# A change to a kernel

A Trainium2 kernel in Tile for eight cores. Each change is traced through the code before it is run; then its result is given, and at the end why.

## The reference

~~~python
import jax, jax.numpy as jnp
from jax import lax
import numpy as np
D_MODEL = 1024
BATCH = 1
SEQ = 1024
DEPTH = 1
HEAD_DIM = 64
RET_HEADS = 8
DSA_HEADS = 8
RET_WIDTH = RET_HEADS * HEAD_DIM
DSA_WIDTH = DSA_HEADS * HEAD_DIM
MIX_WIDTH = RET_WIDTH + DSA_WIDTH
IDX_HEADS = 8
IDX_DIM = 64
TOPK_MAX = 256
RET_CHUNK = 128
Q_BLOCK = 128
D_FF = 2816
CONV_WIDTH = 3
ROPE_THETA = 10000.0
EPS = 1e-6
IN_SIZES = (RET_WIDTH, RET_WIDTH, RET_WIDTH, RET_WIDTH,
            DSA_WIDTH, HEAD_DIM, HEAD_DIM,
            IDX_HEADS * IDX_DIM, IDX_DIM, IDX_HEADS)
IN_WIDTH = 4 * RET_WIDTH + DSA_WIDTH + 2 * HEAD_DIM + IDX_HEADS * IDX_DIM + IDX_DIM + IDX_HEADS
kernel_name = "hymba_retention_dsa_convglu_sandwich"
def rms_norm(x, g):
    xf = x.astype(jnp.float32)
    y = xf * lax.rsqrt(jnp.mean(xf * xf, axis=-1, keepdims=True) + EPS)
    return (y * g.astype(jnp.float32)).astype(x.dtype)
def rope_tables(seq_len, dim):
    inv = ROPE_THETA ** (-jnp.arange(0, dim, 2, dtype=jnp.float32) / dim)
    ang = jnp.arange(seq_len, dtype=jnp.float32)[:, None] * inv[None, :]
    return jnp.cos(ang), jnp.sin(ang)
def apply_rope(x, cos, sin):
    shape = (cos.shape[0],) + (1,) * (x.ndim - 3) + (cos.shape[1],)
    c = cos.reshape(shape)
    s = sin.reshape(shape)
    xf = x.astype(jnp.float32)
    x1, x2 = jnp.split(xf, 2, axis=-1)
    return jnp.concatenate([x1 * c - x2 * s, x2 * c + x1 * s], axis=-1).astype(x.dtype)
def split_columns(p):
    pts, acc = [], 0
    for n in IN_SIZES[:-1]:
        acc += n
        pts.append(acc)
    return jnp.split(p, pts, axis=-1)
def retention(q, k, v, gate):
    B, S, H, d = q.shape
    C = RET_CHUNK
    N = S // C
    f32 = jnp.float32
    log_g = jnp.log(1.0 - 2.0 ** (-5.0 - jnp.arange(H, dtype=f32)))
    qf = q.astype(f32).reshape(B, N, C, H, d)
    kf = (k.astype(f32) * d ** -0.5).reshape(B, N, C, H, d)
    vf = v.astype(f32).reshape(B, N, C, H, d)
    pos = jnp.arange(C, dtype=f32)
    diff = pos[:, None] - pos[None, :]
    decay_in = jnp.where(diff >= 0, jnp.exp(log_g[:, None, None] * jnp.maximum(diff, 0.0)), 0.0)
    scores = jnp.einsum('bnchd,bnmhd->bnhcm', qf, kf) * decay_in[None, None]
    inner = jnp.einsum('bnhcm,bnmhd->bnchd', scores, vf)
    zeta = jnp.exp(log_g[:, None] * (C - 1.0 - pos)[None, :])
    chunk_state = jnp.einsum('bnmhk,hm,bnmhv->bnhkv', kf, zeta, vf)
    chunk_decay = jnp.exp(log_g * C)[None, :, None, None]
    def step(R, s):
        return chunk_decay * R + s, R
    _, prev = lax.scan(step, jnp.zeros((B, H, d, d), f32), jnp.moveaxis(chunk_state, 1, 0))
    prev = jnp.moveaxis(prev, 0, 1)
    xi = jnp.exp(log_g[:, None] * (pos + 1.0)[None, :])
    cross = jnp.einsum('bnchk,bnhkv,hc->bnchv', qf, prev, xi)
    o = (inner + cross).reshape(B, S, H, d)
    o = o * lax.rsqrt(jnp.mean(o * o, axis=-1, keepdims=True) + EPS)
    o = o * jax.nn.silu(gate.astype(f32).reshape(B, S, H, d))
    return o.reshape(B, S, H * d).astype(q.dtype)
def dsa_attention(q, k, v, qi, ki, wi):
    B, S, H, d = q.shape
    k_sel = min(TOPK_MAX, S // 4)
    NB = S // Q_BLOCK
    wi = wi * (IDX_HEADS ** -0.5 * IDX_DIM ** -0.5)
    def to_blocks(a):
        return jnp.moveaxis(a.reshape((B, NB, Q_BLOCK) + a.shape[2:]), 1, 0)
    key_pos = jnp.arange(S, dtype=jnp.int32)
    def block_fn(args):
        qb, qib, wib, blk = args
        t = blk * Q_BLOCK + jnp.arange(Q_BLOCK, dtype=jnp.int32)
        rel = jax.nn.relu(jnp.einsum('bthe,bse->bths', qib, ki))
        iscore = jnp.einsum('bths,bth->bts', rel, wib).astype(jnp.float32)
        causal = key_pos[None, :] <= t[:, None]
        iscore = jnp.where(causal[None], iscore, -jnp.inf)
        _, sel = lax.top_k(iscore, k_sel)
        valid = sel <= t[None, :, None]
        k_g = jax.vmap(lambda kb, ib: kb[ib])(k, sel)
        v_g = jax.vmap(lambda vb, ib: vb[ib])(v, sel)
        logits = jnp.einsum('bthd,btkd->bhtk', qb, k_g).astype(jnp.float32) * d ** -0.5
        logits = jnp.where(valid[:, None], logits, -1e30)
        p = jax.nn.softmax(logits, axis=-1).astype(v.dtype)
        return jnp.einsum('bhtk,btkd->bthd', p, v_g)
    out = lax.map(block_fn, (to_blocks(q), to_blocks(qi), to_blocks(wi),
                             jnp.arange(NB, dtype=jnp.int32)))
    return jnp.moveaxis(out, 0, 1).reshape(B, S, H * d)
def causal_dwconv(h, w, b):
    S = h.shape[1]
    hp = jnp.pad(h, ((0, 0), (CONV_WIDTH - 1, 0), (0, 0)))
    y = b
    for j in range(CONV_WIDTH):
        y = y + hp[:, j:j + S] * w[j]
    return y
def setup_float32(seed: int = 0) -> dict:
    key = jax.random.key(0)
    ks = jax.random.split(key, 11)
    f32 = jnp.float32
    nrm = lambda k, shape, scale: jax.random.normal(k, shape, f32) * scale
    gain = lambda k: 1.0 + 0.02 * jax.random.normal(k, (DEPTH, D_MODEL), f32)
    return {
        "x": jax.random.normal(ks[0], (BATCH, SEQ, D_MODEL), f32),
        "mix_norm_pre": gain(ks[1]),
        "mix_norm_post": gain(ks[2]),
        "w_in": nrm(ks[3], (DEPTH, D_MODEL, IN_WIDTH), D_MODEL ** -0.5),
        "w_out": nrm(ks[4], (DEPTH, MIX_WIDTH, D_MODEL), MIX_WIDTH ** -0.5),
        "ffn_norm_pre": gain(ks[5]),
        "ffn_norm_post": gain(ks[6]),
        "w_up": nrm(ks[7], (DEPTH, D_MODEL, 2 * D_FF), D_MODEL ** -0.5),
        "conv_w": nrm(ks[8], (DEPTH, CONV_WIDTH, 2 * D_FF), CONV_WIDTH ** -0.5),
        "conv_b": nrm(ks[9], (DEPTH, 2 * D_FF), 0.01),
        "w_down": nrm(ks[10], (DEPTH, D_FF, D_MODEL), D_FF ** -0.5),
    }
def reference_float32(x, mix_norm_pre, mix_norm_post, w_in, w_out, ffn_norm_pre, ffn_norm_post,
              w_up, conv_w, conv_b, w_down):
    B, S, _ = x.shape
    cos_h, sin_h = rope_tables(S, HEAD_DIM)
    cos_i, sin_i = rope_tables(S, IDX_DIM)
    h = x
    for l in range(DEPTH):
        hn = rms_norm(h, mix_norm_pre[l])
        proj = hn @ w_in[l]
        rq, rk, rv, rg, aq, ak, av, iq, ik, iw = split_columns(proj)
        rq = apply_rope(rq.reshape(B, S, RET_HEADS, HEAD_DIM), cos_h, sin_h)
        rk = apply_rope(rk.reshape(B, S, RET_HEADS, HEAD_DIM), cos_h, sin_h)
        rv = rv.reshape(B, S, RET_HEADS, HEAD_DIM)
        ret_out = retention(rq, rk, rv, rg)
        aq = apply_rope(aq.reshape(B, S, DSA_HEADS, HEAD_DIM), cos_h, sin_h)
        ak = apply_rope(ak, cos_h, sin_h)
        iq = apply_rope(iq.reshape(B, S, IDX_HEADS, IDX_DIM), cos_i, sin_i)
        ik = apply_rope(ik, cos_i, sin_i)
        att_out = dsa_attention(aq, ak, av, iq, ik, iw)
        mixed = jnp.concatenate([ret_out, att_out], axis=-1) @ w_out[l]
        h = h + rms_norm(mixed, mix_norm_post[l])
        hn = rms_norm(h, ffn_norm_pre[l])
        up = causal_dwconv(hn @ w_up[l], conv_w[l], conv_b[l])
        g, u = jnp.split(up, 2, axis=-1)
        ffn = (jax.nn.silu(g) * u) @ w_down[l]
        h = h + rms_norm(ffn, ffn_norm_post[l])
    return h
_drawn_inputs = setup_float32
def setup_float32(seed=0):
    import zlib
    import numpy as np
    out = dict(_drawn_inputs(seed))
    spreads = {}
    factors = {'mix_norm_post': 3.387, 'ffn_norm_pre': 3.242, 'ffn_norm_post': 4.76, 'conv_b': 6.842}
    for name, (base, spread) in spreads.items():
        noise = np.random.default_rng([zlib.crc32(name.encode()), seed]).standard_normal(out[name].shape)
        drawn = base * np.exp(spread * noise) if base else spread * noise
        out[name] = __import__('jax').numpy.asarray(drawn.astype(out[name].dtype))
    for name, factor in factors.items():
        out[name] = (out[name] * factor).astype(out[name].dtype)
    return out
def setup_inputs():
    return {k: jnp.asarray(v).astype(jnp.bfloat16) for k, v in setup_float32(0).items()}
def reference(**inputs):
    out = reference_float32(**{k: v.astype(jnp.float32) for k, v in inputs.items()})
    return jax.tree.map(lambda v: v.astype(jnp.bfloat16), out)
~~~

## The kernel

This version passes the check below. Parts that the changes do not touch are left out, as marked.

~~~python
import contextlib
import numpy as np
import ml_dtypes
import concourse.bass as bass
from concourse import mybir
from concourse.replica_groups import PhysicalAddress, get_dma_mask_from_physical, logical_to_physical_core_id
BF = mybir.dt.bfloat16
F16 = mybir.dt.float16
F32 = mybir.dt.float32
ALU = mybir.AluOpType
ACT = mybir.ActivationFunctionType
PSUM = bass.MemoryType.PSUM
GROUP = [list(range(8))]
ROUNDS = 7
HALF = -512.0
NEG = -1e30
# ... lines 17 to 27 stand in the diff
    inv = np.float32(10000.0) ** (-np.arange(0, 64, 2, dtype=np.float32) / np.float32(64))
    ang = np.arange(1024, dtype=np.float32)[:, None] * inv[None]
    lg = np.log(1.0 - 2.0 ** (-5.0 - np.arange(8, dtype=np.float64)))
    loc = np.arange(128, dtype=np.float64)
    p = np.arange(128)
    rows = np.zeros((1024, C_END), np.float32)
    for n in range(8):
        sl = slice(n * 128, (n + 1) * 128)
        t = 128 * (p // 16) + 16 * n + p % 16
        rows[sl, C_COS:C_COS + 32] = np.cos(ang[t])
        rows[sl, C_SIN:C_SIN + 32] = np.sin(ang[t])
        rows[sl, C_POS] = t
        rows[sl, C_BRK] = 1.0 / np.maximum(t + 1 - 255, 1.0)
        rows[sl, C_BRK + 1] = 1.0 / 256
        rows[sl, C_CAP] = np.where(t < 256, -5.5e4, 3e38)
        rows[sl, C_EI:C_EI + 16] = p[:, None] % 16 == np.arange(16)
        rows[sl, C_GS:C_GS + 8] = p[:, None] // 16 == np.arange(8)
        rows[sl, C_COC:C_COC + 32] = np.cos(ang[sl])
# ... lines 46 to 57 stand in the diff
            c = C_W + (s * ROUNDS + r) * 5
            rows[:, c:c + 3] = sign * w
            rows[:, c + 3] = -sign * w * (0.75 * i if r + 2 < ROUNDS else 0.5)
            if r + 1 == ROUNDS:
                rows[:, c:c + 4] = 2 * w, 0, 0, -2 * w
    return rows
def root_of(arm):
# ... lines 65 to 75 left out
def kernel(tc, ins, outs):
    nc = tc.nc
    out = outs[0]
    PE, V, A, G, S = nc.tensor, nc.vector, nc.scalar, nc.gpsimd, nc.sync
    tab_d = nc.inline_tensor(_tables(), name="rowtab")
    idh_d = nc.inline_tensor(np.eye(128, dtype=np.float16), name="identh")
    idb_d = nc.inline_tensor(np.eye(128).astype(ml_dtypes.bfloat16), name="identb")
    def after(inst, earlier, cls=mybir.DependencyClass.Sync):
# ... lines 84 to 94 left out
    ORD = {mybir.EngineType.PE, mybir.EngineType.Activation, mybir.EngineType.DVE, mybir.EngineType.SP, mybir.EngineType.Pool}
    with contextlib.ExitStack() as es:
        cst = es.enter_context(tc.tile_pool(name="cst", bufs=1))
        wk = es.enter_context(tc.tile_pool(name="wk", bufs=1))
        at_cm = tc.tile_pool(name="at", bufs=1)
        at = at_cm.__enter__()
        ps_cm = tc.tile_pool(name="ps", bufs=1, space=PSUM)
# ... lines 102 to 104 left out
        def big():
            return ps.tile([128, 1024], F32, name="big", tag="big", bufs=2)
        def sm(dt=F32):
            return ps.tile([128, 512] if dt == F32 else [128, 1024], dt, name="sm", tag="sm", bufs=4)
        A.preload_act_table_set("natural_log_exp_and_others")
        xc = at.tile([128, 1024], BF, name="xc")
        S.dma_start(out=xc[:], in_=ins["x"][0])
        xb = wk.tile([128, 1024], BF, name="xb")
# ... lines 113 to 120 left out
        gb = cst.tile([128, 4, 1024], BF, name="gb")
        A.dma_start(out=gb[:, 0], in_=ins["mix_norm_pre"][0:1, :].to_broadcast([128, 1024]))
        idh = cst.tile([128, 128], F16, name="idh")
        A.dma_start(out=idh[:], in_=idh_d[:, :])
        tab = cst.tile([128, C_END], F32, name="tab")
        S.dma_start(out=tab[:], in_=tab_d[bass.ds(pid * 128, 128), :])
        w_in = ins["w_in"][0].rearrange("(k p) c -> p k c", p=128)
        wi = wk.tile([128, 8, 3272], BF, name="wi", tag="wbig")
# ... lines 129 to 135 stand in the diff
        V.memset(eps6[:, 1:2], 1e-19)
        V.memset(eps6[:, 2:3], 0.01)
        fz = at.tile([128, 512], BF, name="fz")
        V.memset(fz[:], 0.0)
        iot = at.tile([128, 1024], F32, name="iot", tag="t4", bufs=3)
        G.iota(iot[:], [[1, 1024]], base=0, channel_multiplier=0, allow_small_or_imprecise_dtypes=True)
        iotp = at.tile([128, 128], F32, name="iotp")
        G.iota(iotp[:], [[1, 128]], base=0, channel_multiplier=-1, allow_small_or_imprecise_dtypes=True)
        def warm(n, lhs, rhs):
            f = sm()
            for _ in range(n):
                PE.matmul(f[:], lhs, rhs, start=True, stop=True)
        def rstd(ss, n, k, name):
            t = wk.tile([128, k], F32, name=name + "a")
            A.activation(t[:], ss, ACT.Ln, scale=1.0 / n, bias=eps6[:, 0:1])
            r = wk.tile([128, k], F32, name=name + "r")
            last = A.activation(r[:], t[:], ACT.Exp, scale=-0.5)
            return r, last
        def t4(src, k0):
            p = sm(F16)
            for k in range(4):
                PE.transpose(p[:, k * 128:(k + 1) * 128], src[:, (k0 + k) * 128:(k0 + k + 1) * 128], idh[:])
            return p[:, 0:512].rearrange("p (k r) -> p k r", k=4)
        warm(11, fz[:, 0:128], fz[:])
        junk = at.tile([128, 1024], BF, name="junk", tag="pr", bufs=2)
        ss0 = at.tile([128, 2], F32, name="ss0")
        A.activation(junk[:], xc[:], ACT.Square, accum_out=ss0[:, 0:1])
        xg = at.tile([128, 1024], F32, name="xg", tag="t4", bufs=3)
        V.tensor_tensor(xg[:], xc[:], gb[:, 0], ALU.mult)
        r0, _ = rstd(ss0[:, 0:1], 1024, 1, "r0")
        xs = at.tile([128, 1024], F16, name="xs", tag="t2b", bufs=2)
        hTc = at.tile([128, 8, 128], F16, name="hTc")
        for c in range(2):
            V.tensor_scalar(xs[:, c * 512:(c + 1) * 512], xg[:, c * 512:(c + 1) * 512], r0[:], None, ALU.mult)
        for c in range(2):
            V.tensor_copy(hTc[:, 4 * c:4 * c + 4, :], t4(xs, 4 * c))
        xg2 = at.tile([128, 1024], F32, name="xg2", tag="t4", bufs=3)
        G.tensor_tensor(xg2[:], xb[:], gb[:, 0], ALU.mult)
        A.activation(junk[:], xb[:], ACT.Square, accum_out=ss0[:, 1:2])
        r02, _ = rstd(ss0[:, 1:2], 1024, 1, "r02")
        xs2 = at.tile([128, 1024], F16, name="xs2", tag="t2b", bufs=2)
        hTs = at.tile([128, 8, 128], F16, name="hTs")
        warm(3, fz[:, 0:128], fz[:])
        def proj(dst, c0, n, h=None):
            h = hTs if h is None else h
            for k in range(8):
                PE.matmul(dst, h[:, k, :], wi[:, k, c0:c0 + n], start=(k == 0), stop=(k == 7))
        tabs = (tab[:, C_COS:C_COS + 32], tab[:, C_SIN:C_SIN + 32])
        tabc = (tab[:, C_COC:C_COC + 32], tab[:, C_SIC:C_SIC + 32])
        def rope_mul(E, src, H, name, tag, bufs, cs):
            t1 = at.tile([128, H, 2, 32], F32, name=name + "t1", tag=tag, bufs=bufs)
            t2 = at.tile([128, H, 2, 32], F32, name=name + "t2", tag=tag, bufs=bufs)
            for t, tb in ((t1, cs[0]), (t2, cs[1])):
                tb = tb.unsqueeze(1).unsqueeze(1) if len(tb.shape) == 2 else tb.unsqueeze(2)
                E.tensor_tensor(t[:], src, tb.to_broadcast([128, H, 2, 32]), ALU.mult)
            return t1[:], t2[:]
        def rope_add(E, dst, t12):
            t1, t2 = t12
            E.tensor_tensor(dst[:, :, 0:32], t1[:, :, 0], t2[:, :, 1], ALU.subtract)
            E.tensor_tensor(dst[:, :, 32:64], t1[:, :, 1], t2[:, :, 0], ALU.add)
        def halves(p):
# ... lines 197 to 204 stand in the diff
        for c in range(2):
            A.activation(xs2[:, c * 512:(c + 1) * 512], xg2[:, c * 512:(c + 1) * 512], ACT.Copy, scale=r02[:])
        ks2 = at.tile([128, 2, 64], F16, name="ks2")
        rope_add(V, ks2, rope_mul(V, halves(pk[:, 0:128]), 2, "kr", "t2k", 3, tabc))
        pay = at.tile([128, 192], F16, name="pay")
        A.copy(pay[:, 128:192], pk[:, 128:192])
        pkt = sm(F16)
        PE.transpose(pkt[:, 0:128], ks2[:].rearrange("p a b -> p (a b)"), idh[:])
        payw = A.copy(pay[:, 0:128], pkt[:, 0:128])
        for c in range(2):
            V.tensor_copy(hTs[:, 4 * c:4 * c + 4, :], t4(xs2, 4 * c))
        ev = at.tile([128, 8, 192], F16, name="ev")
        with tc.collective(replica_groups=GROUP, shared_outs=[ev[:]], sems=1) as cc:
            (recv,) = cc.sems
            inc = cc.remote_dma_broadcast_einops(ev[:], pay[:], remote_sem=recv, repeat="R p f -> S p R f")
            cc.wait_inc(recv, inc, acquire=[ev[:]])
        rtab = []
        for w, col in ((0, C_XI), (1, C_KAP)):
            cs = []
            for a in range(2):
                t = at.tile([128, 8, 32], F32, name=f"rtab{w}{a}")
                G.tensor_tensor(t[:], tabc[a].unsqueeze(1).to_broadcast([128, 8, 32]),
                                tab[:, col:col + 8].unsqueeze(2).to_broadcast([128, 8, 32]), ALU.mult)
                cs.append(t[:])
# ... lines 229 to 235 stand in the diff
        for k in range(0, 8, 2):
            bulk(wo[:, k:k + 2], w_out[:, k:k + 2])
        for i, nm in ((1, "mix_norm_post"), (2, "ffn_norm_pre"), (3, "ffn_norm_post")):
            bulk(gb[:, i], ins[nm][0:1, :].to_broadcast([128, 1024]))
        idb = cst.tile([128, 128], BF, name="idb")
        bulk(idb[:], idb_d[:, :])
        cA = cst.tile([88, 128], BF, name="cA")
        bulk(cA[0:44, :], ins["conv_b"][0].rearrange("(t p) -> t p", p=128))
        bulk(cA[44:88, :], ins["conv_w"][0, 2].rearrange("(t p) -> t p", p=128))
        cB = cst.tile([88, 128], BF, name="cB")
# ... lines 246 to 249 left out
        wus = [None] * NCH
        def load_up(ci, pool, behind=None):
            tgu = pool.tile([128, 2, 8, 256], BF, name=f"wu{ci}", tag=f"wu{ci}")
            for gu in range(2):
                c0 = 2816 * gu + ci * 256
                bulk(tgu[:, gu], w_up[:, :, c0:c0 + 256], behind=behind)
            wus[ci] = tgu
# ... lines 257 to 262 stand in the diff
                PE.transpose(p[:, j * 128:(j + 1) * 128], src[:, 2 * (j0 + j):2 * (j0 + j) + 2].rearrange("p a b -> p (a b)"), idh[:])
            return p[:, 0:256].rearrange("p (j r) -> p j r", j=2)
        def pe_t4(src):
            p = sm(F16)
            for j in range(4):
                PE.transpose(p[:, j * 128:(j + 1) * 128], src[:, 2 * j:2 * j + 2].rearrange("p a b -> p (a b)"), idh[:])
            return p[:, 0:512].rearrange("p (j r) -> p j r", j=4)
        piw = sm()
        proj(piw[:, 0:8], 3264, 8)
        iws = at.tile([128, 8], F32, name="iws")
        V.tensor_copy(iws[:], piw[:, 0:8])
        pq = []
        for c in range(2):
            pq.append(sm())
            proj(pq[c][:, 0:256], 2688 + 256 * c, 256)
        maskb = at.tile([128, 1024], BF, name="maskb", tag="mb")
        wmx = at.tile([128, 1], F32, name="wmx")
        V.tensor_reduce(wmx[:], iws[:], mybir.AxisListType.X, ALU.max, apply_absolute_value=True)
        V.tensor_scalar(wmx[:], wmx[:], 128.0, 1e-20, ALU.mult, ALU.add)
        V.reciprocal(wmx[:], wmx[:])
# ... lines 283 to 295 stand in the diff
                PE.transpose(p[0:64, h * 128:(h + 1) * 128], iqs[:, 4 * c + h], idh[:])
            (V.tensor_copy if c == 0 else A.copy)(iqT[0:64].rearrange("p g h i -> p h g i")[:, 4 * c:4 * c + 4],
                                                  p[0:64, 0:512].rearrange("p (h g i) -> p h g i", h=4, g=8))
        rqs = at.tile([128, 16, 64], F16, name="rqs")
        rv = at.tile([128, 8, 64], F16, name="rv")
        rg = at.tile([128, 512], F32, name="rg", tag="t2b", bufs=2)
# ... lines 302 to 308 stand in the diff
        of = at.tile([128, 8, 64], F32, name="of", tag="t2b", bufs=2)
        st = {}
        def project(c0, h=hTc):
            p = sm()
            proj(p[:], c0, 512, h)
            return p
        def side(w, p):
# ... lines 316 to 330 stand in the diff
            side(0, project(0))
        def step_aq():
            p = project(2048, hTs)
            rf = at.tile([128, 512], F32, name="rf", tag="rf", bufs=2)
            A.copy(rf[:], p[:])
            rope_add(G, aqs, rope_mul(G, halves(rf[:]), 8, "ar", "t2k", 3, tabs))
        def step_aqT(c):
            p = sm(F16)
            for h in range(4):
                PE.transpose(p[64:128, h * 128:(h + 1) * 128], aqs[:, 4 * c + h], idh[:])
            A.copy(aqT[64:128].rearrange("p g h i -> p h g i")[:, 4 * c:4 * c + 4],
                   p[64:128, 0:512].rearrange("p (h g i) -> p h g i", h=4, g=8))
        def step_logits():
            st["lp"] = [logits(0), logits(1)]
        def step_g():
            st["pg"] = project(1536)
        def step_gcopy():
            p = st["pg"]
            A.copy(rg[:], p[:])
            A.activation(eg[:], p[:], ACT.Exp, scale=-1.0)
            G.tensor_scalar(eg[:], eg[:], 1e30, 1.0, ALU.min, ALU.add)
        def step_gate():
# ... lines 353 to 366 stand in the diff
                                                     remote_sem=recv, repeat="R p f -> S p R f")
                cc.wait_inc(recv, inc, acquire=[sev[:]])
        def step_kT():
            A.copy(rT[:, 1], pe_t4(rqs[:, 8:16]))
        def step_qT():
            A.copy(rT[:, 0], pe_t4(rqs[:, 0:8]))
        def step_scores(half):
            scr = sm()
            lo = 64 * half
            for j in range(4):
                PE.matmul(scr[:, j * 128:(j + 1) * 128], rT[lo:lo + 64, 1, j, :], rT[lo:lo + 64, 0, j, :], start=True, stop=True)
            hs = slice(4 * half, 4 * half + 4)
# ... lines 379 to 390 stand in the diff
                PE.matmul(po[:, j * 128:(j + 1) * 128], rT[:, 0, j, :], prev[:, j, :], start=True, stop=False)
                for half in range(2):
                    h = 2 * j + half
                    PE.matmul(po[:, h * 64:(h + 1) * 64], sc0[:, half * 4 + j, :], rv[:, h, :], start=False, stop=(half == 1))
# ... lines 395 to 401 stand in the diff
            V.tensor_reduce(oss[:], st["o2"][:], mybir.AxisListType.X, ALU.add)
            rr, _ = rstd(oss[:], 64, 8, "rr_")
            ros = at.tile([128, 8, 64], F16, name="ros", tag="iqr")
            G.tensor_tensor(ros[:], of[:], rr[:].unsqueeze(2).to_broadcast([128, 8, 64]), ALU.mult)
            with tc.collective(replica_groups=GROUP, shared_outs=[rosr[:]], sems=1) as cc:
                (recv,) = cc.sems
                inc = cc.remote_dma_broadcast_einops(rosr[:].rearrange("p h d -> p (h d)").rearrange_multi_partition("(r i) f -> r i f", r=8),
# ... lines 409 to 445 stand in the diff
                A.activation(ra[:, 0:w], sp[:, 0:w], ACT.Relu, scale=0.125)
            else:
# ... lines 448 to 457 stand in the diff
                masks()
            if u >= 2:
                weigh(u - 2)
        weigh(len(half_units) - 2)
        weigh(len(half_units) - 1)
        isc = at.tile([128, 1024], F16, name="isc")
        ssq = at.tile([128, 3], F32, name="ssq")
        for c in range(2):
            sl = slice(c * 512, (c + 1) * 512)
            A.activation(junk[:, sl], scp[c], ACT.Square, accum_out=ssq[:, c:c + 1])
        V.tensor_tensor(isc[:, 0:512], scp[0], maskb[:, 0:512], ALU.add)
        V.tensor_tensor(ssq[:, 2:3], ssq[:, 0:1], ssq[:, 1:2], ALU.add)
        V.tensor_tensor(isc[:, 512:1024], scp[1], maskb[:, 512:1024], ALU.add)
        l2 = at.tile([128, 2], F32, name="l2")
        A.activation(l2[:], tab[:, C_BRK:C_BRK + 2], ACT.Ln, scale=ssq[:, 2:3], bias=eps6[:, 1:2])
        sq2 = at.tile([128, 2], F32, name="sq2")
        A.activation(sq2[:], l2[:], ACT.Exp, scale=0.5, bias=eps6[:, 2:3])
        aqs = at.tile([128, 8, 64], F16, name="aqs")
        w0 = at.tile([128, 1], F32, name="w0")
        V.tensor_tensor(w0[:], sq2[:, 0:1], sq2[:, 1:2], ALU.add)
        W = at.tile([128, 3, ROUNDS + 1, 5], F32, name="W")
        V.tensor_scalar(W[:, :, 0:ROUNDS], tab[:, C_W:C_W + 15 * ROUNDS].rearrange("p (s r c) -> p s r c", s=3, c=5), w0[:], None, ALU.mult)
# ... lines 480 to 496 stand in the diff
            for g, c0, n, off in UNITS[u]:
# ... lines 498 to 509 stand in the diff
            pt = sm(F16)
            for b in range(0, n, 128):
                PE.transpose(pt[:, b:b + 128], prs[u][:, b:b + 128], idh[:])
            pT = at.tile([128, 1024], F16, name="pT", tag="pT", bufs=2)
            V.tensor_copy(pT[:, 0:n], pt[:, 0:n])
            pTs[u] = pT
        def values(u):
            if u == 0:
# ... lines 518 to 542 stand in the diff
            if quad:
                A.activation(junk2[:], isc[:], ACT.Sign, bias=W[:, 1, r, 4:5], accum_out=CC[:, r, 1:2])
                count(r, 2)
            for step in gaps[r]:
                step()
            for s in ((1, 0, 2) if r + 2 < ROUNDS else (0,)):
                V.scalar_tensor_tensor(o3[:, s], CC[:, r], HALF, W[:, s, r], ALU.is_ge, ALU.mult, accum_out=W[:, s, r + 1, 4:5])
        thr = at.tile([128, 1], F32, name="thr")
        V.tensor_scalar(thr[:], W[:, 0, ROUNDS, 4:5], tab[:, C_CAP:C_CAP + 1], None, ALU.min)
        V.tensor_scalar(selb[:], isc[:], thr[:], NEG, ALU.is_lt, ALU.mult)
        retT = wk.tile([128, 4, 128], F16, name="retT")
        attT = wk.tile([128, 4, 128], F16, name="attT")
        def step_retT():
            V.tensor_copy(retT[:], pe_t4(rosr))
        def outp(ks):
            for k in ks:
                lh = retT[:, k, :] if k < 4 else attT[:, k - 4, :]
                for c in range(2):
                    PE.matmul(pm[c], lh, wo[:, k, c * 512:(c + 1) * 512], start=(k == 0), stop=(k == 7))
        masked(0, st["lp"][0])
# ... lines 563 to 580 stand in the diff
            if u >= 2:
                att_t(u - 2)
        pm = [big(), big()]
        pm = [p[:, 0:512] for p in pm]
        values(4)
        scale_out(4)
        att_t(3)
# ... lines 588 to 590 left out
        for c in range(2):
            for k in range(4, 8):
                PE.matmul(pm[c], attT[:, k - 4, :], wo[:, k, c * 512:(c + 1) * 512], start=False, stop=(k == 7))
        at_cm.__exit__(None, None, None)
        ff = es.enter_context(tc.tile_pool(name="ff", bufs=1, reuse_waits="tile"))
        wd = wk.tile([128, 22, 1024], BF, name="wd", tag="wbig")
# ... lines 597 to 600 left out
        HALVES = (slice(0, 512), slice(512, 1024))
        junkf = ff.tile([128, 1024], BF, name="junkf")
        def row_sum(name, srcs):
            ss = ff.tile([128, 3], F32, name=name)
            for c in range(2):
                A.activation(junkf[:, HALVES[c]], srcs[c], ACT.Square, accum_out=ss[:, c:c + 1])
            return ss
        def total(ss):
            V.tensor_tensor(ss[:, 2:3], ss[:, 0:1], ss[:, 1:2], ALU.add)
            return ss[:, 2:3]
        ss1 = row_sum("ss1", pm)
        warm(3, idb[:], wo[:, 0, 0:512])
        warm(4, idb[:], junkf[:, HALVES[0]])
        warm(4, idb[:], junkf[:, HALVES[1]])
        t1 = ff.tile([128, 1024], F32, name="t1", tag="f4", bufs=2)
# ... lines 616 to 618 left out
        r1, _ = rstd(tot1, 1024, 1, "r1")
# ... lines 620 to 664 left out
        pf_pool = es.enter_context(tc.tile_pool(name="pf", bufs=1, space=PSUM, reuse_waits="tile"))
# ... lines 666 to 670 left out
        for j in range(22):
# ... lines 672 to 689 left out
            sg = ff.tile([128, 128], F32, name="sg", tag="sg", bufs=4)
# ... lines 691 to 710 left out
        r3, _ = rstd(tot3, 1024, 1, "r3")
        PIECES = ((0, 384), (384, 640))
        obs, oevs = [], []
        for i, (c0, n) in enumerate(PIECES):
# ... lines 715 to 717 left out
        for i, (c0, n) in enumerate(PIECES):
# ... lines 719 to 733 left out
        for i, (c0, n) in enumerate(PIECES):
# ... lines 735 to 738 left out
~~~

## The check

Each version is built for the chip and then run in the instruction-level simulator with its race detector on. The run must end, and the outputs must be finite and agree with the reference within bounds. A version can fail by a data race, a semaphore race, a deadlock, NaN or inf, wrong values, a read of memory that it has not written, or a refusal by the build. The simulator fills memory that was never written with NaN and refuses most reads of bytes that still belong to an earlier tile. Tile gives a tile its slot at its first write; tiles of one tag take their slots in the order in which the code first writes them, while other ready work may be reordered; a deadlock over slots is found when the kernel is built.

## Change 1, to the kernel above

~~~diff
--- before.py
+++ after.py
@@ -17,11 +17,12 @@
 HIDDEN = -6e4
 C_COS, C_SIN, C_POS, C_BRK, C_CAP, C_EI, C_GS, C_W = 0, 32, 64, 65, 67, 68, 84, 92
 C_COC = C_W + 15 * ROUNDS
-C_SIC, C_XI, C_KAP, C_COEF, C_END = C_COC + 32, C_COC + 64, C_COC + 72, C_COC + 80, C_COC + 112
-UNITS = (((7, 0, 512, 0), (7, 512, 512, 512)), ((6, 0, 512, 0), (6, 512, 384, 512), (0, 0, 128, 896)),
-         ((5, 0, 512, 0), (5, 512, 256, 512), (1, 0, 256, 768)), ((4, 0, 512, 0), (4, 512, 128, 512), (2, 0, 384, 640)),
+C_SIC, C_XI, C_KAP, C_UP, C_DN, C_MSK, C_END = C_COC + 32, C_COC + 64, C_COC + 72, C_COC + 80, C_COC + 84, C_COC + 88, C_COC + 95
+UNITS = (((7, 0, 512, 0), (7, 512, 512, 512)), ((0, 0, 128, 0), (6, 0, 384, 128), (6, 384, 512, 512)),
+         ((1, 0, 256, 0), (5, 0, 256, 256), (5, 256, 512, 512)), ((2, 0, 384, 0), (4, 0, 128, 384), (4, 128, 512, 512)),
          ((3, 0, 512, 0),))
-SPANS = (((7, 0, 1024),), ((6, 0, 896), (0, 896, 128)), ((5, 0, 768), (1, 768, 256)), ((4, 0, 640), (2, 640, 384)), ((3, 0, 512),))
+SPANS = (((7, 0, 1024),), ((0, 0, 128), (6, 128, 896)), ((1, 0, 256), (5, 256, 768)), ((2, 0, 384), (4, 384, 640)), ((3, 0, 512),))
+SLOT = {7: 0, 0: 1, 6: 2, 1: 3, 5: 4, 2: 5, 4: 6, 3: 7}
 def input_shard_spec():
     return {"x": (None, ("core_a", "core_b", "hbm"), None)}
 def _tables():
@@ -46,12 +47,12 @@
         rows[sl, C_SIC:C_SIC + 32] = np.sin(ang[sl])
         rows[sl, C_XI:C_XI + 8] = np.exp(lg[None] * (loc[:, None] + 1.0))
         rows[sl, C_KAP:C_KAP + 8] = np.exp(-lg[None] * (loc[:, None] + 1.0)) * 64 ** -0.5
-        for m in range(n):
-            for pr in range(4):
-                for half in range(2):
-                    c = np.exp(lg[2 * pr + half] * 128.0 * (n - m))
-                    a = n * 128 + half * 64
-                    rows[a:a + 64, C_COEF + m * 4 + pr] = c
+        for pr in range(4):
+            for half in range(2):
+                a = n * 128 + half * 64
+                rows[a:a + 64, C_UP + pr] = np.exp(-lg[2 * pr + half] * 128.0 * n)
+                rows[a:a + 64, C_DN + pr] = np.exp(lg[2 * pr + half] * 128.0 * n)
+        rows[sl, C_MSK:C_MSK + n] = 1.0
     for r in range(ROUNDS):
         w = 4.0 ** -(r + 1)
         for s, (sign, i) in enumerate(((1, 1), (-1, 2), (1, 3))):
@@ -129,7 +130,7 @@
         pida = A.partition_id()
         bulk(wi[:, :, 3200:3272], w_in[:, :, 3200:3272])
         bulk(wi[:, :, 2560:2688], w_in[:, :, 2560:2688])
-        for c0 in (2688, 2944, 512):
+        for c0 in (2688, 2944):
             bulk(wi[:, :, c0:c0 + 256], w_in[:, :, c0:c0 + 256])
         eps6 = cst.tile([128, 3], F32, name="eps6")
         V.memset(eps6[:, 0:1], 1e-6)
@@ -197,8 +198,10 @@
             return p.rearrange("p (h t d) -> p h t d", t=2, d=32)
         def heads(p):
             return p[:, 0:512].rearrange("p (h d) -> p h d", h=8)
+        iqT = at.tile([128, 8, 8, 16], F16, name="iqT", tag="iqs0")
         wg = at.tile([128, 1152], F16, name="wg", tag="wg")
         G.memset(wg[:], 0.0)
+        G.memset(iqT[64:128], 0.0)
         pk = sm()
         proj(pk[:, 0:64], 3200, 64, hTc)
         proj(pk[:, 64:192], 2560, 128, hTc)
@@ -229,7 +232,7 @@
             rtab.append(cs)
         rep = at.tile([128, 8, 8, 16], BF, name="rep")
         G.tensor_copy(rep[:], idh[:].rearrange("p (g i) -> p g i", g=8).unsqueeze(2).to_broadcast([128, 8, 8, 16]))
-        for i, c0 in enumerate((768, 2048, 2304, 1024, 1280, 0, 256, 1536, 1792)):
+        for i, c0 in enumerate((512, 768, 2048, 2304, 1024, 1280, 0, 256, 1536, 1792)):
             bulk(wi[:, :, c0:c0 + 256], w_in[:, :, c0:c0 + 256], behind=payw if i == 0 else None)
         wo = cst.tile([128, 8, 1024], BF, name="wo")
         w_out = ins["w_out"][0].rearrange("(k p) c -> p k c", p=128)
@@ -257,6 +260,15 @@
         NRES = 4
         for ci in range(NRES):
             load_up(ci, cst)
+        CC = at.tile([128, ROUNDS, 5], F32, name="CC")
+        G.memset(CC[:], 1.0)
+        prev = at.tile([128, 4, 128], F16, name="prev")
+        G.memset(prev[:], 0.0)
+        dgm = at.tile([128, 7, 128], F16, name="dgm")
+        G.tensor_tensor(dgm[:], idh[:].unsqueeze(1).to_broadcast([128, 7, 128]),
+                        tab[:, C_MSK:C_MSK + 7].unsqueeze(2).to_broadcast([128, 7, 128]), ALU.mult)
+        aqT = at.tile([128, 8, 8, 16], F16, name="aqT")
+        G.memset(aqT[0:64], 0.0)
         def pe_t2(src, j0):
             p = sm(F16)
             for j in range(2):
@@ -283,13 +295,10 @@
         V.tensor_scalar(iws[:], iws[:], wmx[:], None, ALU.mult)
         ei = tab[:, C_EI:C_EI + 16].unsqueeze(1).to_broadcast([128, 8, 16])
         gs = at.tile([128, 8], F16, name="gs")
-        V.tensor_copy(gs[:], tab[:, C_GS:C_GS + 8])
-        lw = at.tile([128, 8, 16], F16, name="lw", tag="t1k", bufs=2)
-        V.tensor_tensor(lw[:], ei, iws[:].unsqueeze(2).to_broadcast([128, 8, 16]), ALU.mult)
+        lw = at.tile([128, 8, 16], F16, name="lw", tag="t2k", bufs=3)
         iqs = at.tile([128, 8, 64], F16, name="iqs", tag="iqr")
-        iqT = at.tile([128, 8, 8, 16], F16, name="iqT", tag="iqs0")
         def half_rope(c):
-            rope_add(V, iqs[:, 4 * c:4 * c + 4], rope_mul(V, halves(pq[c][:, 0:256]), 4, f"qr{c}", "t1k", 2, tabs))
+            rope_add(V, iqs[:, 4 * c:4 * c + 4], rope_mul(V, halves(pq[c][:, 0:256]), 4, f"qr{c}", "t1k", 4, tabs))
         def half_turn(c):
             p = sm(F16)
             for h in range(4):
@@ -302,7 +311,6 @@
         eg = at.tile([128, 512], F32, name="eg")
         spay = at.tile([128, 4, 64], BF, name="spay")
         sev = at.tile([128, 8, 4, 64], BF, name="sev")
-        aqT = at.tile([128, 8, 8, 16], F16, name="aqT")
         rT = at.tile([128, 2, 4, 128], F16, name="rT")
         sc0 = at.tile([128, 8, 128], F16, name="sc0", tag="iqs0")
         rosr = at.tile([128, 8, 64], F16, name="rosr")
@@ -316,15 +324,9 @@
             rf = at.tile([128, 512], F32, name="rf", tag="rf", bufs=2)
             A.copy(rf[:], p[:])
             rope_add(G, rqs[:, 8 * w:8 * w + 8], rope_mul(G, halves(rf[:]), 8, f"rr{w}", "t2k", 3, rtab[w]))
-        def make_dgc():
-            dgc = at.tile([128, 28, 128], F16, name="dgc")
-            for c in range(4):
-                G.tensor_tensor(dgc[:, 7 * c:7 * c + 7], idh[:].unsqueeze(1).to_broadcast([128, 7, 128]),
-                            tab[:, C_COEF + 7 * c:C_COEF + 7 * c + 7].unsqueeze(2).to_broadcast([128, 7, 128]), ALU.mult)
-            return dgc
         def step_k():
+            pkk = project(512)
             side(1, pkk)
-            st["dgc"] = make_dgc()
         def step_v():
             A.copy(rv[:], heads(project(1024)))
         def step_q():
@@ -353,14 +355,16 @@
             A.activation(eg[:], eg[:], ACT.Ln)
             A.activation(eg[:], eg[:], ACT.Exp, scale=-1.0)
             G.tensor_tensor(eg[:], eg[:], rg[:], ALU.mult)
+            G.tensor_tensor(of[:], of[:], eg[:].rearrange("p (h d) -> p h d", h=8), ALU.mult)
         def step_state():
             pst = sm()
             for j in range(4):
                 PE.matmul(pst[:, j * 128:(j + 1) * 128], rqs[:, 8 + 2 * j:10 + 2 * j].rearrange("p a b -> p (a b)"),
                           rv[:, 2 * j:2 * j + 2].rearrange("p a b -> p (a b)"), start=True, stop=True)
             pst3 = pst[:, 0:512].rearrange("p (j d) -> p j d", j=4)
-            A.copy(spay[0:64], pst3[0:64, :, 0:64])
-            A.copy(spay[64:128], pst3[64:128, :, 64:128])
+            for half in range(2):
+                q = slice(64 * half, 64 * half + 64)
+                V.tensor_tensor(spay[q], pst3[q, :, q], tab[q, C_UP:C_UP + 4].unsqueeze(2).to_broadcast([64, 4, 64]), ALU.mult)
             with tc.collective(replica_groups=GROUP, shared_outs=[sev[:]], sems=1) as cc:
                 (recv,) = cc.sems
                 inc = cc.remote_dma_broadcast_einops(sev[:].rearrange("p r j d -> p r (j d)"), spay[:].rearrange("p j d -> p (j d)"),
@@ -379,12 +383,12 @@
             V.tensor_tensor(sc0[:, hs], scr[:].rearrange("p (h c) -> p h c", h=4), c01[:].unsqueeze(1).to_broadcast([128, 4, 128]), ALU.mult)
         def step_prev():
             pp = sm()
-            for j in range(4):
-                for m in range(7):
-                    PE.matmul(pp[:, j * 64:(j + 1) * 64], st["dgc"][:, m * 4 + j, :], sev[:, m, j, :], start=(m == 0), stop=(m == 6))
+            for m in range(7):
+                PE.matmul(pp[:, 0:256], dgm[:, m], sev[:, m].rearrange("p j d -> p (j d)"), start=(m == 0), stop=(m == 6))
             pp3 = pp[:, 0:256].rearrange("p (j d) -> p j d", j=4)
-            A.copy(prev[0:64, :, 0:64], pp3[0:64])
-            A.copy(prev[64:128, :, 64:128], pp3[64:128])
+            for half in range(2):
+                q = slice(64 * half, 64 * half + 64)
+                V.tensor_tensor(prev[q, :, q], pp3[q], tab[q, C_DN:C_DN + 4].unsqueeze(2).to_broadcast([64, 4, 64]), ALU.mult)
         def step_out():
             po = sm()
             for j in range(4):
@@ -395,7 +399,6 @@
             A.copy(of[:], heads(po))
             o2 = at.tile([128, 8, 64], F32, name="o2", tag="t2k", bufs=3)
             A.activation(o2[:], heads(po), ACT.Square)
-            G.tensor_tensor(of[:], of[:], eg[:].rearrange("p (h d) -> p h d", h=8), ALU.mult)
             st["o2"] = o2
         def step_norm():
             oss = at.tile([128, 8], F32, name="oss")
@@ -409,37 +412,39 @@
                                                      ros[:].rearrange("p h d -> p (h d)").rearrange_multi_partition("(s i) f -> s i f", s=8),
                                                      remote_sem=recv, rearrange="R S i f -> S R i f")
                 cc.wait_inc(recv, inc, acquire=[rosr[:]])
+        warm(2, fz[:, 0:128], fz[:])
         half_rope(0)
+        half_rope(1)
+        half_turn(0)
+        warm(2, fz[:, 0:128], fz[:])
+        half_turn(1)
+        V.tensor_copy(gs[:], tab[:, C_GS:C_GS + 8])
+        V.tensor_tensor(lw[:], ei, iws[:].unsqueeze(2).to_broadcast([128, 8, 16]), ALU.mult)
         pw = sm()
         PE.matmul(pw[:, 0:8], lw[:].rearrange("p h i -> p (h i)"), gs[:], start=True, stop=True)
-        warm(6, fz[:, 0:128], fz[:])
-        half_turn(0)
-        half_rope(1)
-        pkk = sm()
-        proj(pkk[:, 0:512], 512, 512, hTc)
-        half_turn(1)
-        step_k()
+        warm(4, fz[:, 0:128], fz[:])
         V.tensor_tensor(wg[:, 0:1152].rearrange("p (g s) -> p g s", s=144)[:, :, 0:16], ei,
                         pw[:, 0:8].unsqueeze(2).to_broadcast([128, 8, 16]), ALU.mult)
         c01 = cst.tile([128, 128], F16, name="c01")
         def masks():
             V.tensor_scalar(maskb[:], iot[:], tab[:, C_POS:C_POS + 1], HIDDEN, ALU.is_gt, ALU.mult)
             V.tensor_scalar(c01[:], iotp[:], 0.0, None, ALU.is_ge)
-        CC = at.tile([128, ROUNDS, 5], F32, name="CC")
-        G.memset(CC[:], 1.0)
-        prev = at.tile([128, 4, 128], F16, name="prev")
-        G.memset(prev[:], 0.0)
         scp = [big()[:, 0:512], big()[:, 0:512]]
         half_units = [tuple(sg for sg in u if (sg[3] < 512) == (half == 0)) for u in UNITS for half in range(2)]
         half_units = [u for u in half_units if u]
-        last_of = {sg[1] // 512: (n, sg[0]) for n, u in enumerate(half_units) for sg in u}
+        pieces = []
+        for n, u in enumerate(half_units):
+            for g, c0, k, off in u:
+                cuts = [c0] + [512] * (c0 < 512 < c0 + k) + [c0 + k]
+                pieces += [(n, g, a, b - a, off % 512 + a - c0) for a, b in zip(cuts, cuts[1:])]
+        last_of = {a // 512: (n, g) for n, g, a, k, off in pieces}
         rls = {}
-        def blocks(lo, c0, n):
-            return ev[lo:lo + 64, c0 // 128:(c0 + n) // 128, 0:128]
+        def blocks(c0, n):
+            return ev[:, c0 // 128:(c0 + n) // 128, 0:128]
         def score(u):
             sp = sm()
             for g, c0, n, off in half_units[u]:
-                PE.matmul(sp[:, off % 512:off % 512 + n], iqT[0:64, g].rearrange("p h i -> p (h i)"), blocks(0, c0, n), start=True, stop=True)
+                PE.matmul(sp[:, off % 512:off % 512 + n], iqT[:, g].rearrange("p h i -> p (h i)"), blocks(c0, n), start=True, stop=True)
             w = sum(sg[2] for sg in half_units[u])
             ra = at.tile([128, 512], F16, name="rl", tag="rl", bufs=6)
             if u % 2 == 0:
@@ -448,10 +453,11 @@
                 V.tensor_scalar(ra[:, 0:w], sp[:, 0:w], 0.0, 0.125, ALU.max, ALU.mult)
             rls[u] = ra
         def weigh(u):
-            for g, c0, n, off in half_units[u]:
-                b, o = c0 // 512, c0 % 512
-                PE.matmul(scp[b][:, o:o + n], wg[:, g * 128:(g + 1) * 128], rls[u][:, off % 512:off % 512 + n],
-                          start=(g == 7), stop=(last_of[b] == (u, g)))
+            for n, g, c0, k, off in pieces:
+                if n == u:
+                    b, o = c0 // 512, c0 % 512
+                    PE.matmul(scp[b][:, o:o + k], wg[:, g * 128:(g + 1) * 128], rls[u][:, off:off + k],
+                              start=(g == 7), stop=(last_of[b] == (u, g)))
         for u in range(len(half_units)):
             score(u)
             if u == 3:
@@ -480,17 +486,18 @@
         V.scalar_tensor_tensor(W[:, 1, 0, 4:5], W[:, 1, 0, 0:1], 2.0, sq2[:, 0:1], ALU.mult, ALU.add)
         V.scalar_tensor_tensor(W[:, 0, 0, 4:5], W[:, 0, 0, 0:1], 1.0, sq2[:, 0:1], ALU.mult, ALU.subtract)
         V.scalar_tensor_tensor(W[:, 2, 0, 4:5], W[:, 2, 0, 0:1], 3.0, sq2[:, 0:1], ALU.mult, ALU.subtract)
+        junk3 = at.tile([128, 1024], BF, name="junk3", tag="wg")
         junk2 = at.tile([128, 1024], BF, name="junk2", tag="pr", bufs=2)
         o3 = at.tile([128, 3, 5], F32, name="o3")
         mn = at.tile([128, 8], F32, name="mn")
         den = at.tile([128, 8], F32, name="den")
         rden = at.tile([128, 8], F32, name="rden")
-        ats = at.tile([128, 8, 2, 64], F16, name="ats", tag="wg")
+        ats = at.tile([128, 8, 64], F16, name="ats", tag="wg")
         selb = at.tile([128, 1024], BF, name="selb", tag="mb")
         def logits(u):
             lp = big()
             for g, c0, n, off in UNITS[u]:
-                PE.matmul(lp[:, off:off + n], aqT[64:128, g].rearrange("p h i -> p (h i)"), blocks(64, c0, n), start=(off % 512 == 0), stop=False)
+                PE.matmul(lp[:, off:off + n], aqT[:, g].rearrange("p h i -> p (h i)"), blocks(c0, n), start=(off % 512 == 0), stop=False)
             return lp
         lms, prs, pTs = {}, {}, {}
         def masked(u, lp):
@@ -498,12 +505,12 @@
                 PE.matmul(lp[:, off:off + n], rep[:, g].rearrange("p h i -> p (h i)"), selb[:, c0:c0 + n], start=False, stop=((off + n) % 512 == 0))
             lm = at.tile([128, 1024], F32, name="lm", tag="t4", bufs=3)
             for g, off, w in SPANS[u]:
-                V.tensor_scalar(lm[:, off:off + w], lp[:, off:off + w], -0.125, 3e38, ALU.mult, ALU.min, accum_out=mn[:, g:g + 1])
+                V.tensor_scalar(lm[:, off:off + w], lp[:, off:off + w], -0.125, 3e38, ALU.mult, ALU.min, accum_out=mn[:, SLOT[g]:SLOT[g] + 1])
             lms[u] = lm
         def expo(u):
             pr = at.tile([128, 1024], F16, name="pr", tag="pr", bufs=2)
             for g, off, w in SPANS[u]:
-                A.activation(pr[:, off:off + w], lms[u][:, off:off + w], ACT.Exp, bias=mn[:, g:g + 1], scale=-1.0, accum_out=den[:, g:g + 1])
+                A.activation(pr[:, off:off + w], lms[u][:, off:off + w], ACT.Exp, bias=mn[:, SLOT[g]:SLOT[g] + 1], scale=-1.0, accum_out=den[:, SLOT[g]:SLOT[g] + 1])
             prs[u] = pr
         def turn(u):
             n = sum(w for _, _, w in SPANS[u])
@@ -518,25 +525,31 @@
                 st["pav"] = sm()
             for g, off, w in SPANS[u]:
                 for b in range(w // 128):
-                    PE.matmul(st["pav"][:, g * 64:(g + 1) * 64], pTs[u][:, off + b * 128:off + (b + 1) * 128], ev[:, b, 128:192],
+                    PE.matmul(st["pav"][:, SLOT[g] * 64:(SLOT[g] + 1) * 64], pTs[u][:, off + b * 128:off + (b + 1) * 128], ev[:, b, 128:192],
                               start=(b == 0), stop=(b == w // 128 - 1))
         def scale_out(u):
-            for g, _, _ in SPANS[u]:
-                V.reciprocal(rden[:, g:g + 1], den[:, g:g + 1])
-                V.tensor_scalar(ats[:, g], st["pav"][:, g * 64:(g + 1) * 64].unsqueeze(1).to_broadcast([128, 2, 64]), rden[:, g:g + 1], None, ALU.mult)
+            a = SLOT[SPANS[u][0][0]]
+            b = a + len(SPANS[u])
+            V.reciprocal(rden[:, a:b], den[:, a:b])
+            V.tensor_tensor(ats[:, a:b], st["pav"][:, a * 64:b * 64].rearrange("p (n d) -> p n d", d=64),
+                            rden[:, a:b].unsqueeze(2).to_broadcast([128, b - a, 64]), ALU.mult)
         def att_t(u):
             p = sm(F16)
-            for n, (g, _, _) in enumerate(SPANS[u]):
-                PE.transpose(p[:, n * 128:(n + 1) * 128], ats[:, g].rearrange("p t d -> p (t d)"), idh[:])
-            for n, (g, _, _) in enumerate(SPANS[u]):
-                q = p[:, n * 128:(n + 1) * 128].rearrange("p (j t i) -> p t j i", t=2, i=16)
-                for par, E in ((0, V.tensor_copy), (1, A.copy)):
-                    hp_ = slice(64 * par, 64 * par + 64)
-                    E(attT[hp_, :, 16 * g:16 * g + 16], q[hp_, par])
-        gaps = [(step_aq,), (step_v,), (step_state,), (step_q,), (lambda: step_aqT(0),), (lambda: step_aqT(1), step_g),
-                (step_logits, step_gcopy, step_kT, step_qT)]
+            gs_ = [g for g, _, _ in SPANS[u]]
+            for n, g in enumerate(gs_):
+                for par in range(2):
+                    PE.transpose(p[64 * par:64 * par + 64, n * 128:(n + 1) * 128], ats[:, SLOT[g]], idh[:])
+            a4 = attT[:].rearrange("p j (g i) -> p j g i", i=16)
+            step = gs_[-1] - gs_[0] if len(gs_) > 1 else 1
+            for par in range(2):
+                q = slice(64 * par, 64 * par + 64)
+                A.copy(a4[q, :, gs_[0]:gs_[-1] + 1:step],
+                       p[q, 0:128 * len(gs_)].rearrange("p (g j t i) -> p t j g i", t=2, i=16, j=4)[:, par])
+        step_k()
+        gaps = [(step_aq,), (step_v,), (step_state,), (step_q,), (lambda: step_aqT(0),), (lambda: step_aqT(1), step_g, lambda: warm(6, idh[:], hTc[:, 0:4])),
+                (step_logits, step_gcopy, step_kT, step_qT, step_prev)]
         def count(r, s):
-            V.tensor_scalar(junk[:], isc[:], W[:, s, r, 4:5], -768.0, ALU.is_ge, ALU.add, accum_out=CC[:, r, s:s + 1])
+            V.tensor_scalar((junk3 if s else junk)[:], isc[:], W[:, s, r, 4:5], -768.0, ALU.is_ge, ALU.add, accum_out=CC[:, r, s:s + 1])
         for r in range(ROUNDS):
             quad = r + 1 < ROUNDS
             count(r, 0)
@@ -563,18 +576,17 @@
         expo(0)
         masked(1, st["lp"][1])
         step_scores(0)
+        expo(1)
         step_scores(1)
-        step_gate()
-        expo(1)
-        steps = {0: (step_prev,), 1: (step_out,), 2: (step_norm,), 3: (), 4: ()}
+        steps = {0: (step_out,), 1: (step_gate,), 2: (step_norm,), 3: (), 4: ()}
         for u in range(5):
+            if u + 2 < 5:
+                masked(u + 2, logits(u + 2))
             turn(u)
             if u + 2 < 5:
-                masked(u + 2, logits(u + 2))
+                expo(u + 2)
             for step in steps[u]:
                 step()
-            if u + 2 < 5:
-                expo(u + 2)
             if u:
                 values(u - 1)
                 scale_out(u - 1)
~~~

### Trace

1. Hunks, in order.
- Constants: `C_COEF` (32 columns) becomes `C_UP`, `C_DN`, `C_MSK` (4+4+7). `UNITS`/`SPANS` are re-laid so the short group comes first, and `SLOT` is new.
- Tables: decay is split into an up factor, a down factor and a mask.
- Loads: columns 512..767 of `wi` move to the later list.
- `iqT` is made earlier, with rows 64:128 zeroed. `CC`, `prev`, `dgm` and `aqT` (rows 0:64 zeroed) move up.
- `lw` moves to tag `t2k`; `t1k` gets 4 buffers; the `gs` copy is later.
- `dgc` is gone. `step_k` projects for itself and is called later.
- `step_state`/`step_prev` multiply on VectorE. The gating of `of` moves to `step_gate`.
- Warm-ups and rope order change.
- Scoring uses all 128 partitions; `pieces` splits `weigh`.
- `junk3` shares tag `wg`; `ats` shrinks; `mn`, `den`, `pav` use `SLOT`; `scale_out` and `att_t` are rewritten.
- `step_prev` goes into the last gap; the final loop is reordered.

2. Tables. `C_MSK` is at `C_COC + 88` and `C_END` at `+ 95`; for n=7, `C_MSK:C_MSK + n` fills exactly seven columns and ends at `C_END`. For n=0 it is empty. The old weight was exp(lg·128·(n−m)); the new one is the sender's exp(−lg·128·m) times the receiver's exp(lg·128·n), the same product. Rows a..a+63 follow the half, as before.

3. Range: does the up factor overflow? For head 0, lg ≈ −0.0317, and m=7 gives exp(28.4) ≈ 2e12. `spay` and `sev` are BF, whose exponent range is fp32's, and PSUM is fp32. A masked block contributes 0 times a finite value, so no NaN. `prev` is F16 only after `C_DN` scales the sum back. Relative rounding in bf16 is scale-free. Not a fault.

4. `step_state` operands: `pst3[q, :, q]` with q=64:128 is partitions 64.. and columns 64.., as the removed copies had. One input is in PSUM, the other is `tab[q]` in SBUF, both [64,4,64] and both starting at partition 64. The PSUM page allows one tensor input from PSUM. `step_prev` has the same form, writing `prev[q, :, q]` over the early memset. For m=0..6, `PE.matmul(pp[:, 0:256], dgm[:, m], ...)` is one accumulation group over 256 columns, start at m=0 and stop at m=6. `dgm` is written by GpSimd from `idh` and `tab`, both SBUF, before this.

5. K grows from 64 to 128. Are all rows written, and do the extra rows cancel? `pay[:, 0:128]` is the transpose of the two rotated keys, so `ev` holds ik on rows 0-63 and ak on 64-127, all finite. `iqT` rows 64:128 are zero by `G.memset(iqT[64:128], 0.0)`, while `half_turn` writes 0:64. `aqT` rows 0:64 are zero by `G.memset(aqT[0:64], 0.0)`, while `step_aqT` writes 64:128. Each foreign product is exactly zero, and Tile orders readers after both writers.

6. Scoring layout. The half units number nine: n=0 (7,0,512), n=1 (7,512,512), n=2 (0,0,128)+(6,0,384), n=3 (6,384,512), n=4 (1)+(5,0,256), n=5 (5,256,512), n=6 (2)+(4,0,128), n=7 (4,128,512), n=8 (3). For n=3, `blocks(384, 512)` is blocks 3..6, and `sp` columns are 0..511. Could `weigh` cross a bank of `scp`? The cuts are [384,512,896], giving pieces (384, 128, offset 0) and (512, 384, offset 128). n=5 cuts at 256,512,768 and n=7 at 128,512,640. Each piece lies in one bank.

7. Groups in `weigh`: bank 0 starts with n=0 over 512 columns, bank 1 with n=1 likewise. `last_of[0]` is (8,3) and `last_of[1]` is (7,4). At n=7 the bank-0 piece compares against (8,3) and does not stop; the bank-1 piece stops. Weighing runs in order of u, so no start follows an accumulation.

8. Logits. Unit 1: (0,0,128,0) starts bank 0, (6,0,384,128) overwrites cleared columns without start, and (6,384,512,512) starts bank 1. `masked` stops at off+n = 512 and 1024. `SPANS` (6,128,896) matches contiguous keys 0..895, and `values` takes block b at `off + b*128` against `ev[:, b]`. Correct for g=6, b=0 and b=6 (896..1023).

9. `SLOT`: spans occupy 0; 1,2; 3,4; 5,6; 7. `scale_out(1)` uses a=1, b=3: `rden[:, 1:3]` and `pav[:, 64:192]`, written by `values(1)`. `pav` is the only PSUM input. `mn` and `den` are written under the same indices before use.

10. `att_t`. Each transpose takes [128,64] into 64 partitions at 0 or 64, as `step_aqT` does at 64. Column h·16+i with h=2j+t is split by `(g j t i)`, and `[:, par]` picks head 2j+par, matching `attT[64*par+d, j, 16g+i]`. Slices: 0:7:6 gives 0,6; 1:6:4 gives 1,5; 2:5:2 gives 2,4; singles use step 1. Both sides are [64,4,n,16]. The two column tiles share one PSUM bank, which the PSUM page permits for different column tiles, and the read waits under Tile's bank tracking.

11. Slots. `wg`: the mask weights are last read by `weigh`; `junk3` is first written in `count(0, 2)`; `ats` is first written in `scale_out(0)` after the last count. The order matches with one buffer, and 2048 and 1024 bytes fit under 2304. `iqs0`: `iqT` ends in `score`, then `sc0`. `t1k`: four tiles in four buffers. `t2k`: `lw` follows the two `kr` tiles and is released by `pw`. `t2b`: `rg` now lives to `step_gate` alongside `of`, two tiles in two buffers. That is tight, but `xs` and `xs2` are dead by then.

12. `pr`: `junk`, `junk2`, then pr0, pr1; pr2 in `expo(2)` comes after `turn(0)`, which frees pr0. `t4`: `masked(2)` takes the third lm, and `masked(3)` needs lm0, read by `expo(0)` earlier. `big`: `logits(2)` needs lp0, read by `masked(0)` before; at u=1 `logits(3)` needs lp1, read by `masked(1)`. `sm`: `pav` and briefly `pg` hold slots, leaving at least two of four. No cycle.

13. Gate order: `step_out` writes `of` at u=0, `step_gate` multiplies at u=1, and `step_norm` reads at u=2; the square is taken ungated from `po`, as the reference wants. `eg` is written in gap 6.

14. Remaining. `step_k` runs after its definition, and wi 512..1023 is loaded by the list head and its neighbour. `warm(6, idh[:], hTc[:, 0:4])` moves 512 F16 columns already written, and its output has no reader. Space: `dgc` 7168 bytes goes, `dgm` 1792 and `t1k` 2048 come, a net fall. Lines 588-590 are left out; the printed lines do not depend on a guess there.

15. Weighing: nothing stays open. The riskiest new access is the full-height read of `iqT[:, g]` and `aqT[:, g]`, closed by the two `G.memset` lines; next is the bank-crossing piece, closed by `cuts`. The forecast is a pass, with the remaining doubt in builder rules for the stepped slice.

Verdict before the run: it passes the check (chance of passing: 90 in 100).

### Result

The version passed the check.

## Why change 1 passed

A near version gave wrong values:

~~~text
AssertionError: relative error 1.377453e+00 > 2e-2
assert 1.3774530989267302 < 0.02
~~~

From that version to this one:

~~~diff
--- before.py
+++ after.py
@@ -356,4 +356,5 @@
             A.activation(eg[:], eg[:], ACT.Exp, scale=-1.0)
             G.tensor_tensor(eg[:], eg[:], rg[:], ALU.mult)
+            G.tensor_tensor(of[:], of[:], eg[:].rearrange("p (h d) -> p h d", h=8), ALU.mult)
         def step_state():
             pst = sm()
@@ -399,5 +400,4 @@
             o2 = at.tile([128, 8, 64], F32, name="o2", tag="t2k", bufs=3)
             A.activation(o2[:], heads(po), ACT.Square)
-            G.tensor_tensor(of[:], of[:], eg[:].rearrange("p (h d) -> p h d", h=8), ALU.mult)
             st["o2"] = o2
         def step_norm():
@@ -487,4 +487,5 @@
         V.scalar_tensor_tensor(W[:, 0, 0, 4:5], W[:, 0, 0, 0:1], 1.0, sq2[:, 0:1], ALU.mult, ALU.subtract)
         V.scalar_tensor_tensor(W[:, 2, 0, 4:5], W[:, 2, 0, 0:1], 3.0, sq2[:, 0:1], ALU.mult, ALU.subtract)
+        junk3 = at.tile([128, 1024], BF, name="junk3", tag="wg")
         junk2 = at.tile([128, 1024], BF, name="junk2", tag="pr", bufs=2)
         o3 = at.tile([128, 3, 5], F32, name="o3")
@@ -548,5 +549,4 @@
         gaps = [(step_aq,), (step_v,), (step_state,), (step_q,), (lambda: step_aqT(0),), (lambda: step_aqT(1), step_g, lambda: warm(6, idh[:], hTc[:, 0:4])),
                 (step_logits, step_gcopy, step_kT, step_qT, step_prev)]
-        junk3 = at.tile([128, 1024], BF, name="junk3", tag="wg")
         def count(r, s):
             V.tensor_scalar((junk3 if s else junk)[:], isc[:], W[:, s, r, 4:5], -768.0, ALU.is_ge, ALU.add, accum_out=CC[:, r, s:s + 1])
~~~

The change could most easily break in when the gate is ready. `step_gcopy` leaves `min(exp(-g), 1e30) + 1` in `eg`, and only `step_gate` turns that into `exp(-ln(eg))` and multiplies by `rg`, giving silu. The change also schedules `step_out` at u = 0 and `step_gate` at u = 1. The line that keeps this right is `G.tensor_tensor(of[:], of[:], eg[:]...)`, now last in `step_gate`: there `eg` is final, `of` was written one turn earlier, and `step_norm` reads it at u = 2.

In the near version the same line was the last instruction of `step_out`. So `of` was multiplied by the denominator 1 + exp(-g) instead of g / (1 + exp(-g)), and the finished silu in `eg` was never used. Everything stays finite and ordered, which fits a bare `relative error 1.377453e+00 > 2e-2` and no race report. The other difference between the two versions, the place of the `junk3 = at.tile(...)` line, moves no write: Tile gives a slot at the first write, and in both versions `junk3` is first written in `count(0, 2)`, before `ats`. In the kernel before the change that line was safe because `step_gate()` was called before the loop that ran `step_out`.

The deciding rule comes from the code and the language description: Tile orders conflicting accesses as the code writes them, so a read placed before the final write correctly gets the older value.

On a chip. No chip run of this version is shown, and a pass in the simulator leaves that open.

The trace in hindsight. The forecast was right. Step 13 decided it: it placed `of` at u = 0, the gate at u = 1 and `step_norm` at u = 2, and noted that the square is ungated. It did not say that `eg` holds 1 + exp(-g) until `step_gate`, and step 15 ranked the zeroed rows of `iqT` and `aqT` as the riskiest access instead.

Recounted: nine half units, the cuts at 512, `last_of` of (8,3) and (7,4), the slices 0,6 / 1,5 / 2,4, and 7168 against 1792 plus 2048 bytes. One detail of step 1 is false, without effect on the verdict: it lists `dgm` among the tiles that move up, though the change adds it in place of `dgc`. The pass settles the doubt about the stepped slice in step 15. No verdict rested on left-out lines; step 14 only noted them.

To carry over. When steps of a schedule are reordered and a buffer is finished in place by several of them, check for each reader which stage of the value it gets, since Tile's ordering protects the program order of conflicting accesses and not the intended stage.
